# A change to a kernel

A Trainium2 kernel in raw Bass for eight cores. Each change is traced through the code before it is run; then its result is given, and at the end why.

## The inputs

From the reference program:

~~~python
D_MODEL = 2048
BATCH = 2
SEQ = 4096
DEPTH = 1
ATTN_WIDTH = D_MODEL // 2
ATTN_HEAD_DIM = 128
N_ATTN_HEADS = ATTN_WIDTH // ATTN_HEAD_DIM
SSM_WIDTH = D_MODEL - ATTN_WIDTH
SSM_HEAD_DIM = 64
N_SSM_HEADS = SSM_WIDTH // SSM_HEAD_DIM
N_SSM_GROUPS = 2
SSM_HEADS_PER_GROUP = N_SSM_HEADS // N_SSM_GROUPS
D_STATE = 128
SSM_CONV = 4
SSM_CHUNK = 256
SSM_CONV_CH = SSM_WIDTH + 2 * N_SSM_GROUPS * D_STATE
MOBA_BLOCK = 256
MOBA_TOPK = 3
MOBA_Q_CHUNK = 32
REL_BUCKETS = 32
REL_MAX_DIST = 128
FFN_DIM = 5632
FFN_CONV = 3
IN_COLS = 3 * ATTN_WIDTH + 2 * SSM_WIDTH + 2 * N_SSM_GROUPS * D_STATE + N_SSM_HEADS
EPS = 1e-6
def setup_inputs(seed: int = 0) -> dict:
    key = jax.random.key(seed)
    ks = jax.random.split(key, 24)
    f32 = jnp.float32
    nrm = lambda k, shape, sc: jax.random.normal(k, shape, f32) * sc
    dt0 = jnp.exp(jax.random.uniform(ks[10], (DEPTH, N_SSM_HEADS), f32)
                  * (math.log(0.1) - math.log(0.001)) + math.log(0.001))
    return {
        'x': nrm(ks[0], (BATCH, SEQ, D_MODEL), 1.0),
        'c': nrm(ks[1], (BATCH, D_MODEL), 1.0),
        'w_ada': nrm(ks[2], (DEPTH, D_MODEL, 6 * D_MODEL), 0.5 * D_MODEL ** -0.5),
        'b_ada': nrm(ks[3], (DEPTH, 6 * D_MODEL), 0.01),
        'norm_mix_g': 1.0 + nrm(ks[4], (DEPTH, D_MODEL), 0.05),
        'w_in': nrm(ks[5], (DEPTH, D_MODEL, IN_COLS), D_MODEL ** -0.5),
        'rel_bias': nrm(ks[6], (REL_BUCKETS, N_ATTN_HEADS), 0.2),
        'attn_norm_g': 1.0 + nrm(ks[7], (DEPTH, ATTN_WIDTH), 0.05),
        'conv_ssm_w': nrm(ks[8], (DEPTH, SSM_CONV, SSM_CONV_CH), SSM_CONV ** -0.5),
        'conv_ssm_b': nrm(ks[9], (DEPTH, SSM_CONV_CH), 0.01),
        'dt_bias': dt0 + jnp.log(-jnp.expm1(-dt0)),
        'a_log': jnp.log(jax.random.uniform(ks[11], (DEPTH, N_SSM_HEADS), f32, 1.0, 16.0)),
        'd_skip': 1.0 + nrm(ks[12], (DEPTH, N_SSM_HEADS), 0.1),
        'ssm_norm_g': 1.0 + nrm(ks[13], (DEPTH, SSM_WIDTH), 0.05),
        'w_out': nrm(ks[14], (DEPTH, ATTN_WIDTH + SSM_WIDTH, D_MODEL), (ATTN_WIDTH + SSM_WIDTH) ** -0.5),
        'norm_ffn_g': 1.0 + nrm(ks[15], (DEPTH, D_MODEL), 0.05),
        'w_up': nrm(ks[16], (DEPTH, D_MODEL, 2 * FFN_DIM), D_MODEL ** -0.5),
        'conv_ffn_w': nrm(ks[17], (DEPTH, FFN_CONV, 2 * FFN_DIM), FFN_CONV ** -0.5),
        'conv_ffn_b': nrm(ks[18], (DEPTH, 2 * FFN_DIM), 0.01),
        'w_down': nrm(ks[19], (DEPTH, FFN_DIM, D_MODEL), FFN_DIM ** -0.5),
        'final_norm_g': 1.0 + nrm(ks[20], (D_MODEL,), 0.05),
    }
~~~

## The kernel

This version passes the check below. Parts that the changes do not touch are left out, as marked.

~~~python
import numpy as np
import concourse.bass as bass
import concourse.mybir as mybir
from concourse.bass_utils import run_bass_kernel_spmd
F32 = mybir.dt.float32
BF16 = mybir.dt.bfloat16
AF = mybir.ActivationFunctionType
ALU = mybir.AluOpType
AX = mybir.AxisListType
D = 2048
NT = 32
OWN0 = 23
NOWN = 9
FFN = 5632
NCT = 44
EPS = 1e-6
# ... lines 17 to 23 left out
class Steps:
    def __init__(self, nc, label, names):
        self.sem = nc.alloc_semaphore(label)
        self.names = list(names)
        self.index = {k: i for i, k in enumerate(self.names)}
        assert len(self.index) == len(self.names), label
        self.given = 0
    def step(self, *name):
        assert self.names[self.given % len(self.names)] == name, (name, self.names[self.given % len(self.names)])
        self.given += 1
        return 1
    def at(self, name, i=0):
        return self.sem, i * len(self.names) + self.index[name] + 1
class Banks:
    def __init__(self, names, banks):
        self.names, self.banks = list(names), list(banks)
        self.index = {k: i for i, k in enumerate(self.names)}
    def at(self, name, i=0):
        return self.banks[(i * len(self.names) + self.index[name]) % len(self.banks)]
    def before(self, name, i=0):
        n = i * len(self.names) + self.index[name] - len(self.banks)
        return (self.names[n % len(self.names)], n // len(self.names)) if n >= 0 else None
class Loads:
    def __init__(self, nc, label, slots):
        self.sems = [nc.alloc_semaphore("%s%d" % (label, i)) for i in range(slots)]
        self.slots = slots
    def sem(self, n):
        return self.sems[n % self.slots]
    def landed(self, n):
        return self.sems[n % self.slots], 16 * (n // self.slots + 1)
class Plan:
    def __init__(self, nc, off, end):
        self.nc, self.off, self.end = nc, off, end
    def tile(self, name, cols, dtype):
        size = cols * (4 if dtype == F32 else 2)
        t = self.nc.alloc_sbuf_tensor_at(name, [128, cols], dtype, offset=self.off)
        self.off += (size + 31) // 32 * 32
        assert self.off <= self.end, (name, self.off)
        return t[:, :]
def build_nc():
    nc = bass.Bass("TRN2", target_bir_lowering=False)
    def din(name, shape):
        return nc.dram_tensor(name, list(shape), F32, kind="ExternalInput").ap()
    xl = din("xl", [4096, D])
    smalls = din("smalls", [128, 560])
    consts = din("consts", [128, 512])
    eall_d = din("eall", [16, 2048])
    w_ada = din("w_ada", [D, 6 * D])
    b_ada = din("b_ada", [1, 6 * D])
    vecs = din("vecs", [3, D])
    w_in = din("w_in", [D, IN_COLS])
# ... lines 75 to 98 stand in the diff
    c_arr = sm[:, 48:64]
    dtb = sm[:, 64:80]
    alog = sm[:, 80:96]
    dsk = sm[:, 96:112]
    rb31 = sm[:, 112:120]
    gcat = sm[:, 120:136]
    cw_ssm = sm[:, 136:184]
    cb_ssm = sm[:, 184:196]
# ... lines 107 to 112 stand in the diff
    mk5 = M.tile("mk5", 80, F32)
    ssq_a = M.tile("ssq_a", NOWN * 8, F32)
    ssq_s = M.tile("ssq_s", NOWN * 4, F32)
    junk = M.tile("junk", 256, BF16)
    stat = M.tile("stat", 16, F32)
    base0 = M.off
    fence = nc.alloc_semaphore("fence")
    def meet(e, n):
        e.drain().then_inc(fence, 1)
        e.wait_ge(fence, 5 * n)
    def bcast(src_row):
        return src_row.partition_broadcast(128)[:, 0, :]
    e32 = M.tile("e32", 2048, F32)
    M.off = base0
    NWA = 6
    M.off = base0 + 8192
    wA = [M.tile("wA%d" % i, 2048, F32) for i in range(NWA)]
    mrow = M.tile("mrow", 2048, F32)
    consts_in = nc.alloc_semaphore("consts_in")
# ... lines 132 to 134 left out
    wa_mm = nc.alloc_semaphore("wa_mm")
    brow_in = nc.alloc_semaphore("brow_in")
    mod_add = nc.alloc_semaphore("mod_add")
    modv_out = nc.alloc_semaphore("modv_out")
# ... lines 139 to 144 left out
        sp.dma_start(out=cst, in_=consts[:, :]).then_inc(consts_in, 16)
        sp.dma_start(out=sm, in_=smalls[:, :]).then_inc(consts_in, 16)
        sp.dma_start(out=e32[0:16, :], in_=eall_d[:, :]).then_inc(consts_in, 16)
# ... lines 148 to 154 left out
    def ada_act(act):
# ... lines 156 to 158 left out
        for m in range(6):
# ... lines 160 to 162 left out
            act.dma_start(out=modv[m:m + 1, :], in_=mrow[0:1, :]).then_inc(modv_out, 16)
    def ada_pe(pe):
        pe.wait_ge(*set_a.at(("silu",)))
        for m in range(6):
            for k in range(16):
                n = m * 16 + k
                pe.wait_ge(*wa_in.landed(n))
                for c in range(4):
                    if k == 0 and m > 0:
                        pe.wait_ge(mod_add, 4 * (m - 1) + c + 1)
                    mm = pe.matmul(PS[ACC[c]][0:1, :], sc_silu[:, k:k + 1], wA[n % NWA][:, c * 512:(c + 1) * 512], start=(k == 0), stop=(k == 15))
                mm.then_inc(wa_mm, 1)
    def ada_dve(dve):
        dve.wait_ge(consts_in, 48)
        dve.tensor_copy(out=ident16, in_=ident32).then_inc(set_v.sem, set_v.step("ident"))
        dve.tensor_copy(out=eall16[0:16, :], in_=e32[0:16, :]).then_inc(set_v.sem, set_v.step("eall"))
        dve.wait_ge(*set_a.at(("aexp",)))
        dve.tensor_scalar(out=a_neg, in0=a_neg, scalar1=-1.0, scalar2=None, op0=ALU.mult).then_inc(set_v.sem, set_v.step("aneg"))
# ... lines 181 to 187 left out
        for m in range(6):
            dve.wait_ge(brow_in, 16 * (m + 1))
            dve.wait_ge(wa_mm, 16 * (m + 1))
            for c in range(4):
                dve.tensor_tensor(out=mrow[0:1, c * 512:(c + 1) * 512], in0=PS[ACC[c]][0:1, :], in1=mrow[0:1, c * 512:(c + 1) * 512], op=ALU.add).then_inc(mod_add, 1)
    M.off = base0
# ... lines 194 to 202 left out
    mod_in = nc.alloc_semaphore("mod_in")
    gs_ready = nc.alloc_semaphore("gs_ready")
# ... lines 205 to 208 left out
    def norm_sp(sp):
        sp.dma_start(out=xt[0], in_=bcast(vecs[0:1, :])).then_inc(x_in.sem(0), 16)
        sp.dma_start(out=gs_m, in_=bcast(modv[1:2, :])).then_inc(mod_in, 16)
        sp.dma_start(out=sh_m, in_=bcast(modv[0:1, :])).then_inc(mod_in, 16)
        sp.dma_start(out=xt[1], in_=xl_t[0]).then_inc(x_in.sem(1), 16)
# ... lines 214 to 219 left out
    def norm_act(act):
        for t in range(NT):
            x = xt[(t + 1) % 2]
            act.wait_ge(*x_in.landed(t + 1))
            if t > 0:
                act.wait_ge(*nrm_v.at(("mean",), t - 1))
            act.activation(out=junkbig, in_=x, func=AF.Square, accum_out=stat[:, 0:1]).then_inc(nrm_a.sem, nrm_a.step("sq"))
            act.wait_ge(*nrm_v.at(("mean",), t))
            act.activation(out=stat[:, 1:2], in_=stat[:, 1:2], func=AF.Sqrt).then_inc(nrm_a.sem, nrm_a.step("sqrt"))
            act.wait_ge(*nrm_p.at(("T", 0), t))
            pv = PS[nrm_b.at(("T", 0), t)][:, :].bitcast(BF16).rearrange("p (k t) -> p k t", k=8)
            act.activation(out=hTv[:, 0:8, t * 128:(t + 1) * 128], in_=pv, func=AF.Copy).then_inc(nrm_a.sem, nrm_a.step("ev"))
    def norm_dve(dve):
        dve.wait_ge(*x_in.landed(0))
        dve.wait_ge(mod_in, 32)
        dve.scalar_tensor_tensor(out=gs_m, in0=gs_m, scalar=1.0, in1=xt[0], op0=ALU.add, op1=ALU.mult).then_inc(gs_ready, 1)
        dve.wait_ge(gs_ready, 1)
        for t in range(NT):
            x = xt[(t + 1) % 2]
            dve.wait_ge(*nrm_a.at(("sq",), t))
            if t > 0:
                dve.wait_ge(*nrm_v.at(("xg",), t - 1))
            dve.tensor_scalar(out=stat[:, 1:2], in0=stat[:, 0:1], scalar1=1.0 / D, scalar2=EPS, op0=ALU.mult, op1=ALU.add).then_inc(nrm_v.sem, nrm_v.step("mean"))
            dve.wait_ge(*nrm_a.at(("sqrt",), t))
            dve.reciprocal(out=stat[:, 1:2], in_=stat[:, 1:2]).then_inc(nrm_v.sem, nrm_v.step("rec"))
# ... lines 245 to 254 left out
            dve.tensor_copy(out=hTv[:, 8:16, t * 128:(t + 1) * 128], in_=pv).then_inc(nrm_v.sem, nrm_v.step("ev"))
    def norm_pe(pe):
        for t in range(NT):
            pe.wait_ge(*nrm_v.at(("h16",), t))
            for half in range(2):
# ... lines 260 to 263 left out
                for kk in range(8):
                    kc = half * 8 + kk
                    mm = pe.transpose(pv[:, kk, :], h16[t % 2][:, kc * 128:(kc + 1) * 128], ident16)
                mm.then_inc(nrm_p.sem, nrm_p.step("T", half))
    M.off = baseB
# ... lines 269 to 277 left out
    PT = [M.tile("PT%d" % i, 512, BF16) for i in range(2)]
# ... lines 279 to 292 left out
    pe_names = [("K", tc) for tc in range(8)] + [("V", tg) for tg in range(8)] + [("Q", ci) for ci in range(3)]
# ... lines 294 to 296 left out
    act_names = [("wv",)] + [("k", tc) for tc in range(8)] + [("q", ci) for ci in range(3)]
    dve_names = [("wk",), ("wq",)] + [("ks", tc) for tc in range(8)] + [("v", tg) for tg in range(8)] + [("q16", ci) for ci in range(3)]
# ... lines 299 to 344 left out
    def heads_pe(pe):
# ... lines 346 to 350 left out
        for h in range(8):
            pe.wait_ge(*hd_v.at(("wk",), h))
            for tc in range(8):
                ps = take(("K", tc), h)
                for kc in range(16):
                    mm = pe.matmul(ps[:, :], wkv[:, kc, :], hTv[:, kc, tc * 512:(tc + 1) * 512], start=(kc == 0), stop=(kc == 15))
                mm.then_inc(hd_p.sem, hd_p.step("K", tc))
            pe.wait_ge(*hd_a.at(("wv",), h))
            for tg in range(8):
                ps = take(("V", tg), h)
                for tt in range(4):
                    t = tg * 4 + tt
                    for kc in range(16):
                        mm = pe.matmul(ps[:, tt * 128:(tt + 1) * 128], hTv[:, kc, t * 128:(t + 1) * 128], wvv[:, kc, :], start=(kc == 0), stop=(kc == 15))
                mm.then_inc(hd_p.sem, hd_p.step("V", tg))
            pe.wait_ge(*hd_v.at(("wq",), h))
            for ci, (qt0, nq) in enumerate(CHUNKS):
                ps = take(("Q", ci), h)
                W = nq * 128
                for kc in range(16):
                    mm = pe.matmul(ps[:, 0:W], wqv[:, kc, :], hTv[:, kc, qt0 * 128:qt0 * 128 + W], start=(kc == 0), stop=(kc == 15))
# ... lines 372 to 383 left out
            for ci, (qt0, nq) in enumerate(CHUNKS):
                W = nq * 128
                c0 = (qt0 - OWN0) * 128
                def scores(kt):
                    ps = take(("S", ci, kt), h)
# ... lines 389 to 396 left out
                for kt in range(NKT[ci]):
# ... lines 398 to 402 left out
                    for j in range(nq):
                        qblk = (qt0 + j) // 2
                        if kb <= qblk:
                            mm = pe.matmul(PS[ACC[j]][:, 0:129], PT[sl][:, j * 128:(j + 1) * 128], Vv[:, kt, 0:129], start=(kt == 0), stop=(kt == 2 * qblk + 1))
                    mm.then_inc(hd_p.sem, hd_p.step("PV", ci, kt))
    def heads_act(act):
        for h in range(8):
# ... lines 410 to 416 left out
            for ci, (qt0, nq) in enumerate(CHUNKS):
                W = nq * 128
# ... lines 419 to 421 left out
            for ci, (qt0, nq) in enumerate(CHUNKS):
                W = nq * 128
# ... lines 424 to 444 left out
                    act.activation(out=junk[:, 0:128], in_=osb[n % 2], func=AF.Square, accum_out=ssq_a[:, qi * 8 + h:qi * 8 + h + 1]).then_inc(hd_a.sem, hd_a.step("sq", ci, j))
# ... lines 446 to 448 left out
    def heads_dve(dve):
        dve.memset(Vv[:, :, 128:130], 1.0).then_inc(ones_set, 1)
        for h in range(8):
# ... lines 452 to 465 left out
            for ci, (qt0, nq) in enumerate(CHUNKS):
                W = nq * 128
# ... lines 468 to 488 left out
            for ci, (qt0, nq) in enumerate(CHUNKS):
                W = nq * 128
# ... lines 491 to 507 left out
    M.off = baseB
    wst2 = M.tile("wst2", 2048, F32)
    M.off = baseB
# ... lines 511 to 514 left out
    M.off = baseB + 8192
# ... lines 516 to 552 left out
    pe_names, act_names, bank_names = [], [], []
    dve_names = [("w", i) for i in range(7)] + [("s0",)] + [("u0", u) for u in range(4)]
# ... lines 555 to 623 left out
    def ssd_pe(pe):
        for hg in range(4):
# ... lines 626 to 634 left out
            for what, tc, *more in ssd_walk():
                db = tc % 2
                if what == "MM":
                    for u in range(4 if tc >= 5 else 3):
                        ps = take(("M", tc, u))
                        for kc in range(16):
                            mm = pe.matmul(ps[:, :], wsrc[u][:, kc, :], hTv[:, kc, tc * 512:(tc + 1) * 512], start=(kc == 0), stop=(kc == 15))
                        mm.then_inc(sd_p.sem, sd_p.step("M", tc, u))
                elif what == "CV":
# ... lines 644 to 646 left out
                    ps = take(("X", tc, u))
                    pe.wait_ge(*sd_a.at(("s", tc, u), hg))
                    for tt in range(4):
                        if u < 2:
                            mm = pe.transpose(ps[:, tt * 128:(tt + 1) * 128], xhT[:, tt * 128:(tt + 1) * 128], ident32)
                        else:
                            mm = pe.transpose(ps[:, 0:256].bitcast(BF16)[:, tt * 128:(tt + 1) * 128], BT16[db][:, tt * 128:(tt + 1) * 128], ident16)
                    mm.then_inc(sd_p.sem, sd_p.step("X", tc, u))
                elif what == "Z":
                    for tt in range(4):
# ... lines 657 to 660 left out
                        for kc in range(16):
                            mm = pe.matmul(PS[7][:, lo:260], hTv[:, kc, t * 128:(t + 1) * 128], wzdv[:, kc, lo:260], start=(kc == 0), stop=(kc == 15))
# ... lines 663 to 670 left out
                elif what == "D":
                    for half in range(2):
                        ps = take(("D", tc, half))
# ... lines 674 to 676 left out
                        for c in range(2):
                            tt = 2 * half + c
                            mm = pe.matmul(ps[:, c * 256:(c + 1) * 256], Btok[db][:, tt * 128:(tt + 1) * 128], Xd[:, tt * 256:(tt + 1) * 256], start=True, stop=True)
                        mm.then_inc(sd_p.sem, sd_p.step("D", tc, half))
                else:
                    tt = more[0]
                    so = tt % 2
                    ps = take(("O", tc, tt))
# ... lines 685 to 689 left out
                    for r in range(4):
                        mm = pe.matmul(PS[4 + so][:, r * 128:(r + 1) * 128], lhsD4s[so][:, r * 128:(r + 1) * 128], tri, start=True, stop=True)
                    mm.then_inc(sd_p.sem, sd_p.step("L", tc, tt))
                    pe.wait_ge(*sd_v.at(("mt", tc, tt), hg))
                    for r in range(4):
                        mm = pe.matmul(PS[6][:, r * 64:(r + 1) * 64], MT4s[so][:, r * 128:(r + 1) * 128], xh16[db][:, tt * 256 + r * 64:tt * 256 + (r + 1) * 64], start=True, stop=True)
# ... lines 696 to 708 left out
                        act.activation(out=ubuf[u][:, 4:516], in_=PS[sd_b.at(("M", tc, u), hg)][:, :], func=AF.Copy).then_inc(sd_a.sem, sd_a.step("u", tc, u))
# ... lines 710 to 720 left out
                        act.activation(out=xh16[db].rearrange("p (t c) -> p t c", t=4)[:, :, u * 128:(u + 1) * 128], in_=PS[sd_b.at(("X", tc, u), hg)][:, :].rearrange("p (t c) -> p t c", t=4), func=AF.Copy).then_inc(sd_a.sem, sd_a.step("x", tc, u))
# ... lines 722 to 786 left out
                        dve.tensor_copy(out=Btok[db], in_=PS[sd_b.at(("X", tc, 2), hg)][:, 0:256].bitcast(BF16)).then_inc(sd_v.sem, sd_v.step("bt", tc))
# ... lines 788 to 815 left out
                        dve.tensor_tensor(out=S32, in0=S32, in1=PS[sd_b.at(("D", tc, tt // 2), hg)][:, c:c + 256], op=ALU.add).then_inc(sd_v.sem, sd_v.step("sa", tc, tt))
# ... lines 817 to 826 left out
                    dve.tensor_tensor(out=Gm, in0=pso[:, 256:384], in1=tri, op=ALU.mult).then_inc(sd_v.sem, sd_v.step("gm", tc, tt))
# ... lines 828 to 845 left out
    regH = regX + NCT * 512 * 4
    M.off = regH
# ... lines 848 to 850 left out
    M.off = regX
# ... lines 852 to 856 left out
    M.off = regR
# ... lines 858 to 888 left out
        sp.dma_start(out=gate_m, in_=bcast(modv[2:3, :])).then_inc(mod4_in, 16)
        sp.dma_start(out=xr, in_=bcast(vecs[1:2, :])).then_inc(mod4_in, 16)
        sp.dma_start(out=gs_f, in_=bcast(modv[4:5, :])).then_inc(mod4_in, 16)
        sp.dma_start(out=sh_f, in_=bcast(modv[3:4, :])).then_inc(mod4_in, 16)
# ... lines 893 to 916 left out
            act.activation(out=junkC, in_=xr, func=AF.Square, accum_out=st4[:, 0:1]).then_inc(mx_a.sem, mx_a.step("sq"))
            act.wait_ge(*mx_v.at(("mean",), qi))
            act.activation(out=st4[:, 1:2], in_=st4[:, 1:2], func=AF.Sqrt).then_inc(mx_a.sem, mx_a.step("sqrt"))
# ... lines 920 to 923 left out
    def mix_dve(dve):
# ... lines 925 to 930 left out
        for qi in range(NOWN):
# ... lines 932 to 939 left out
            dve.reciprocal(out=rs[:, 0:3], in_=rs[:, 0:3]).then_inc(mx_v.sem, mx_v.step("rec"))
# ... lines 941 to 951 left out
            for dc in range(4):
                dve.wait_ge(*mx_p.at(("O", dc), qi))
                dve.tensor_tensor(out=Y[:, dc * 512:(dc + 1) * 512], in0=PS[ACC[dc]][:, :], in1=gate_m[:, dc * 512:(dc + 1) * 512], op=ALU.mult).then_inc(mx_v.sem, mx_v.step("gm", dc))
            dve.wait_ge(*mx_v.at(("gm", 3), qi))
            dve.wait_ge(xr_in, 16 * (qi + 1))
            dve.tensor_tensor(out=xr, in0=xr, in1=Y, op=ALU.add).then_inc(mx_v.sem, mx_v.step("xa"))
            dve.wait_ge(*mx_a.at(("sq",), qi))
            dve.tensor_scalar(out=st4[:, 1:2], in0=st4[:, 0:1], scalar1=1.0 / D, scalar2=EPS, op0=ALU.mult, op1=ALU.add).then_inc(mx_v.sem, mx_v.step("mean"))
            dve.wait_ge(*mx_a.at(("sqrt",), qi))
            dve.reciprocal(out=st4[:, 1:2], in_=st4[:, 1:2]).then_inc(mx_v.sem, mx_v.step("rec2"))
            dve.wait_ge(*mx_v.at(("rec2",), qi))
            dve.tensor_tensor(out=st4[:, 1:2], in0=st4[:, 1:2], in1=vtile[:, t:t + 1], op=ALU.mult).then_inc(mx_v.sem, mx_v.step("val"))
# ... lines 964 to 966 left out
            dve.scalar_tensor_tensor(out=xr, in0=xr, scalar=st4[:, 1:2], in1=gs_f, op0=ALU.mult, op1=ALU.mult).then_inc(mx_v.sem, mx_v.step("xg"))
# ... lines 968 to 970 left out
            dve.scalar_tensor_tensor(out=h2_16, in0=sh_f, scalar=vtile[:, t:t + 1], in1=xr, op0=ALU.mult, op1=ALU.add).then_inc(mx_v.sem, mx_v.step("h2"))
# ... lines 972 to 974 left out
    def mix_pe(pe):
        def turn(name, src, qi):
            for half in range(2):
# ... lines 978 to 981 left out
                for kk in range(8):
                    kc = half * 8 + kk
                    mm = pe.transpose(pv[:, kk, :], src[:, kc * 128:(kc + 1) * 128], ident16)
                mm.then_inc(mx_p.sem, mx_p.step(name, half))
        pe.wait_ge(wo_a, 8)
        pe.wait_ge(wo_v, 8)
        for qi in range(NOWN):
# ... lines 989 to 992 left out
            for dc in range(4):
                if qi > 0:
                    pe.wait_ge(*mx_v.at(("gm", dc), qi - 1))
                for kc in range(16):
                    mm = pe.matmul(PS[ACC[dc]][:, :], mxTv[:, kc, :], wo16v[:, kc, dc * 512:(dc + 1) * 512], start=(kc == 0), stop=(kc == 15))
                mm.then_inc(mx_p.sem, mx_p.step("O", dc))
            pe.wait_ge(*mx_v.at(("h2",), qi))
            turn("HT", h2_16, qi)
    M.off = regX
    aT = M.tile("aT", NCT * 1024, BF16)
    aTv = aT.rearrange("p (c t) -> p c t", c=NCT)
    assert M.off == regH
    M.off = regR
# ... lines 1006 to 1010 left out
    up_c = nc.alloc_semaphore("up_c")
# ... lines 1012 to 1017 left out
        for ct in range(NCT):
# ... lines 1019 to 1026 left out
    def up_pool(pool):
        for ct in range(NCT):
            pool.wait_ge(*wu_in[1].landed(ct))
# ... lines 1030 to 1032 left out
    def up_act(act):
        for ct in range(NCT):
            act.wait_ge(*wu_in[0].landed(ct))
            if ct >= 2:
                act.wait_ge(*up_p.at(("U", 0, 2), ct - 2))
            act.activation(out=wu16[ct % 2][0], in_=wu32[ct % 2][0], func=AF.Copy).then_inc(up_a.sem, up_a.step("cg"))
            for gv in range(2):
                if ct > 0:
                    act.wait_ge(*up_v.at(("c", gv, 2), ct - 1))
                for part in range(3):
                    act.wait_ge(*up_p.at(("U", gv, part), ct))
                    ps = PS[up_b.at(("U", gv, part), ct)]
                    if part == 0:
                        act.activation(out=ub2[gv][:, 0:2], in_=ps[:, 126:128], func=AF.Copy).then_inc(up_a.sem, up_a.step("u", gv, part))
                    else:
                        lo = 2 + (part - 1) * 512
                        act.activation(out=ub2[gv][:, lo:lo + 512], in_=ps[:, :], func=AF.Copy).then_inc(up_a.sem, up_a.step("u", gv, part))
            act.wait_ge(*up_v.at(("c", 0, 2), ct))
            act.activation(out=cv2[0], in_=cv2[0], func=AF.Silu).then_inc(up_a.sem, up_a.step("si"))
    def up_dve(dve):
        for ct in range(NCT):
            for gv in range(2):
# ... lines 1055 to 1058 left out
                dve.tensor_scalar(out=cv2[gv], in0=ub2[gv][:, 2:1026], scalar1=cwf[:, i * 3 + 2:i * 3 + 3], scalar2=cbf[:, i:i + 1], op0=ALU.mult, op1=ALU.add).then_inc(up_v.sem, up_v.step("c", gv, 0))
                for jj in range(1, 3):
                    dve.wait_ge(*up_v.at(("c", gv, jj - 1), ct))
                    dve.scalar_tensor_tensor(out=cv2[gv], in0=ub2[gv][:, 2 - jj:1026 - jj], scalar=cwf[:, i * 3 + 2 - jj:i * 3 + 3 - jj], in1=cv2[gv], op0=ALU.mult, op1=ALU.add).then_inc(up_v.sem, up_v.step("c", gv, jj))
            dve.wait_ge(*up_a.at(("si",), ct))
            dve.wait_ge(*up_v.at(("c", 1, 2), ct))
            dve.tensor_tensor(out=aTv[:, ct, :], in0=cv2[0], in1=cv2[1], op=ALU.mult).then_inc(up_v.sem, up_v.step("m"))
    def up_pe(pe):
        for ct in range(NCT):
            for gv in range(2):
                if gv == 0:
                    pe.wait_ge(*up_a.at(("cg",), ct))
                else:
                    pe.wait_ge(up_c, ct + 1)
                wv = wu16[ct % 2][gv].rearrange("p (k c) -> p k c", k=16)
                for part, (lo, hi) in enumerate(PARTS):
                    was = up_b.before(("U", gv, part), ct)
                    if was:
                        pe.wait_ge(*up_a.at(("u",) + was[0][1:], was[1]))
                    ps = PS[up_b.at(("U", gv, part), ct)]
                    for kc in range(16):
# ... lines 1080 to 1215 stand in the diff
            ada_sp(sp)
            meet(sp, 1)
            norm_sp(sp)
            meet(sp, 2)
            heads_sp(sp)
            meet(sp, 3)
            ssd_sp(sp)
            meet(sp, 7)
            mix_sp(sp)
            meet(sp, 8)
# ... lines 1226 to 1233 stand in the diff
            meet(act, 1)
            norm_act(act)
            meet(act, 2)
            heads_act(act)
            meet(act, 3)
            ssd_act(act)
            meet(act, 7)
            mix_act(act)
            meet(act, 8)
# ... lines 1243 to 1250 stand in the diff
            meet(dve, 1)
            norm_dve(dve)
            meet(dve, 2)
            heads_dve(dve)
            meet(dve, 3)
            ssd_dve(dve)
            meet(dve, 7)
            mix_dve(dve)
            meet(dve, 8)
# ... lines 1260 to 1267 stand in the diff
                meet(pool, n)
# ... lines 1269 to 1276 stand in the diff
            meet(pe, 1)
            norm_pe(pe)
            meet(pe, 2)
            heads_pe(pe)
            meet(pe, 3)
            ssd_pe(pe)
            meet(pe, 7)
            mix_pe(pe)
            meet(pe, 8)
# ... lines 1286 to 1292 stand in the diff
    max_exact = 16
    nf = np.maximum(n, max_exact).astype(np.float32)
    large = max_exact + (np.log(nf / max_exact) / np.float32(np.log(128 / max_exact)) * (32 - max_exact)).astype(np.int32)
    large = np.minimum(large, 31)
    return np.where(n < max_exact, n, large)
_NC_CACHE = {}
def kernel(x, c, w_ada, b_ada, norm_mix_g, w_in, rel_bias, attn_norm_g, conv_ssm_w, conv_ssm_b,
           dt_bias, a_log, d_skip, ssm_norm_g, w_out, norm_ffn_g, w_up, conv_ffn_w, conv_ffn_b,
           w_down, final_norm_g):
    if "nc" not in _NC_CACHE:
        _NC_CACHE["nc"] = build_nc()
    nc = _NC_CACHE["nc"]
    in_maps = prep_inputs(x, c, w_ada, b_ada, norm_mix_g, w_in, rel_bias, attn_norm_g, conv_ssm_w, conv_ssm_b,
                          dt_bias, a_log, d_skip, ssm_norm_g, w_out, norm_ffn_g, w_up, conv_ffn_w, conv_ffn_b,
                          w_down, final_norm_g)
    res = run_bass_kernel_spmd(nc, in_maps, core_ids=list(range(8)))
    out = np.zeros((2, 4096, D), np.float32)
# ... lines 1310 to 1313 left out
def prep_inputs(x, c, w_ada, b_ada, norm_mix_g, w_in, rel_bias, attn_norm_g, conv_ssm_w, conv_ssm_b,
# ... lines 1315 to 1331 left out
    for oi, off in enumerate(OFFS):
        dist = off + qq - kk
        bk = rel_bucket_np(dist)
        for h in range(8):
            btiles[h, oi] = np.where(dist >= 0, rb[bk, h], f(NEG))
    sm_common = np.zeros((128, 560), f)
    sm_common[:, 64:80] = np.asarray(dt_bias, f)[0][None, :]
    sm_common[:, 80:96] = np.asarray(a_log, f)[0][None, :]
    sm_common[:, 96:112] = np.asarray(d_skip, f)[0][None, :]
    sm_common[:, 112:120] = rb[31][None, :]
    gc = np.concatenate([np.asarray(attn_norm_g, f)[0], np.asarray(ssm_norm_g, f)[0]])
    sm_common[:, 120:136] = gc.reshape(16, 128).T
    cw = np.asarray(conv_ssm_w, f)[0]
    sm_common[:, 136:184] = cw.reshape(4, 12, 128).transpose(2, 1, 0).reshape(128, 48)
    sm_common[:, 184:196] = np.asarray(conv_ssm_b, f)[0].reshape(12, 128).T
    cf = np.asarray(conv_ffn_w, f)[0]
    sm_common[:, 196:460] = cf.reshape(3, 88, 128).transpose(2, 1, 0).reshape(128, 264)
    sm_common[:, 460:548] = np.asarray(conv_ffn_b, f)[0].reshape(88, 128).T
    vecs = np.stack([np.asarray(norm_mix_g, f)[0], np.asarray(norm_ffn_g, f)[0], np.asarray(final_norm_g, f)])
    shared = {
        "consts": consts, "eall": eall, "w_ada": np.ascontiguousarray(np.asarray(w_ada, f)[0]),
# ... lines 1353 to 1359 stand in the diff
        b, j = core // 4, core % 4
        npad = (3 - j) * 1024
        xl = np.zeros((4096, D), f)
        xl[npad:] = x[b, :(j + 1) * 1024]
        sm = sm_common.copy()
        sm[:, 0:32] = (np.arange(32) * 128 >= npad).astype(f)[None, :]
        sm[:, 32:48] = np.where(np.arange(16) * 256 >= npad, f(0), f(-1e30))[None, :]
        sm[:, 48:64] = np.asarray(c, f)[b].reshape(128, 16)
        d = dict(shared)
        d["xl"] = xl
        d["smalls"] = sm
        in_maps.append(d)
    return in_maps
~~~

## The check

Each version is built for the chip and then run in the instruction-level simulator with its race detector on. The run must end, and the outputs must be finite and agree with the reference within bounds. A version can fail by a data race, a semaphore race, a deadlock, NaN or inf, wrong values, a read of memory that it has not written, or a refusal by the build. The simulator fills memory that was never written with NaN and refuses most reads of bytes that still belong to an earlier tile. The race detector takes semaphore waits and drains, with what follows from them, as order. Queue order serves between TensorE's matmuls and transposes, except in the row-tile case below; on another engine it does not order a compute instruction's write after an earlier compute instruction's read, whatever the distance. It also counts as data races, when nothing orders them, two engines on one PSUM bank and 32-partition quadrant, reads included; two matmuls from different row tiles of one tiling mode into one bank and quadrant; and two Pool instructions in which different Q7 cores both read or both write the same 16 partitions, the cores being counted from each operand's start partition. A wait on an engine's compute instruction covers its earlier compute instructions. Most reads of SBUF or PSUM bytes last written under another tensor's name are refused, padding included.

## Change 1, to the kernel above

~~~diff
--- before.py
+++ after.py
@@ -75,24 +75,23 @@
     btiles = din("btiles", [8, 5, 128, 512])
     w_out = din("w_out", [D, D])
     w_up = din("w_up", [D, 2 * FFN])
-    w_down = din("w_down", [FFN, D])
+    w_down = din("w_down", [88, 128, 1024])
     y_out = nc.dram_tensor("y", [1024, D], F32, kind="ExternalOutput").ap()
     modv = nc.dram_tensor("modv", [6, D], F32).ap()
     ymix = nc.dram_tensor("ymix", [NOWN * 128, D], F32).ap()
     xmid = nc.dram_tensor("xmid", [1024, D], F32).ap()
-    ffsc = nc.dram_tensor("ffsc", [1024, D], F32).ap()
     xl_t = xl.rearrange("(t p) d -> t p d", p=128)
     w_ada_v = w_ada.rearrange("(p k) n -> p k n", k=16)
     w_in_v = w_in.rearrange("(k p) n -> p k n", p=128)
     w_out_v = w_out.rearrange("(k p) n -> p k n", p=128)
     w_up_v = w_up.rearrange("(k p) n -> p k n", p=128)
-    w_down_v = w_down.rearrange("(c p) n -> p c n", p=128)
-    ffsc_v = ffsc.rearrange("(t p) d -> p t d", p=128)
     PS = [nc.alloc_psum_tensor("ps%d" % i, [128, 512], F32) for i in range(8)]
     ACC = [3, 4, 5, 6]
     M = Plan(nc, (nc.sbuf_base + 31) // 32 * 32, nc.sbuf_usable_end)
+    cst_off = M.off
     cst = M.tile("cst", 512, F32)
     ident32, tri, umat, ones32 = cst[:, 0:128], cst[:, 128:256], cst[:, 256:384], cst[:, 384:512]
+    sm_off = M.off
     sm = M.tile("sm", 560, F32)
     vtile = sm[:, 0:32]
     validneg = sm[:, 32:48]
@@ -107,6 +106,7 @@
     cwf = sm[:, 196:460]
     cbf = sm[:, 460:548]
     ident16 = M.tile("ident16", 128, BF16)
+    eall_off = M.off
     eall16 = M.tile("eall16", 2048, BF16)
     sc_silu = M.tile("sc_silu", 16, F32)
     a_neg = M.tile("a_neg", 16, F32)
@@ -1080,136 +1080,178 @@
                         mm = pe.matmul(ps[:, 0:hi - lo], wv[:, kc, :], h2Tv[:, kc, lo:hi], start=(kc == 0), stop=(kc == 15))
                     mm.then_inc(up_p.sem, up_p.step("U", gv, part))
     M.off = regH
-    wd32 = [M.tile("wd32%d" % i, NCT * 128, F32) for i in range(2)]
-    wd16 = [M.tile("wd16%d" % i, NCT * 128, BF16) for i in range(2)]
-    ffT = [M.tile("ffT%d" % i, 512, F32) for i in range(2)]
-    ftok = [M.tile("ftok%d" % i, 512, F32) for i in range(2)]
-    wd_in = Loads(nc, "wd_in", 2)
-    ff_out = Loads(nc, "ff_out", 2)
+    xf = M.tile("xf", 8 * 1536, F32)
+    xfv = xf.rearrange("p (t d) -> p t d", t=8)
+    NWD = 22
+    wd16 = [M.tile("wd16%d" % i, 1024, BF16) for i in range(NWD)]
+    stg_off = M.off
+    wd32 = [M.tile("wd32%d" % i, 1024, F32) for i in range(3)]
+    xm_ = [M.tile("xm%d" % i, 512, F32) for i in range(2)]
+    st2 = M.tile("st2", 48, F32)
+    M.off = stg_off
+    fng = M.tile("fng", 2048, F32)
+    M.off = eall_off
+    gch = [M.tile("gch%d" % i, 512, F32) for i in range(2)]
+    M.off = cst_off
+    x3b = M.tile("x3b", 512, F32)
+    M.off = sm_off
+    junkD = M.tile("junkD", 512, BF16)
+    x3 = [x3b, gch[0]]
+    ssum, smean, srec = st2[:, 32:33], st2[:, 33:34], st2[:, 34:35]
+    wd_in = Loads(nc, "wd_in", 3)
+    xm_in = Loads(nc, "xm_in", 2)
+    gch_in = Loads(nc, "gch_in", 2)
+    fng_in = nc.alloc_semaphore("fng_in")
+    y3_out = Loads(nc, "y3_out", 2)
+    yx_out = nc.alloc_semaphore("yx_out")
     dn_c = nc.alloc_semaphore("dn_c")
-    dn_p = Steps(nc, "dn_p", [("D", 0), ("T", 0), ("D", 1), ("T", 1)])
-    dn_a = Steps(nc, "dn_a", [("cd",), ("f", 0), ("f", 1)])
-    dn_v = Steps(nc, "dn_v", [("t", 0), ("f",), ("t", 1)])
-    dn_b = Banks([("D", 0), ("D", 1)], [0, 1, 2])
-    def cast_done(dt):
-        return dn_a.at(("cd",), dt // 2) if dt % 2 == 0 else (dn_c, dt // 2 + 1)
-    def ff_copied(n):
-        return dn_a.at(("f", n // 2 % 2), n // 4) if n % 2 == 0 else dn_v.at(("f",), n // 2)
+    dn_f = Steps(nc, "dn_f", [("fn", t) for t in range(8)])
+    pe_names = []
+    for dc in range(3):
+        pe_names += [("w", dc, i) for i in range(NWD - 1)] + [("b", dc, t) for t in range(8)]
+    pe_names += [("b", 3, t) for t in range(8)]
+    act_names, dve_names = [], []
+    for dc in range(3):
+        act_names += [("ev", dc, t) for t in (1, 3, 5, 7)] + [("sq", dc, t) for t in range(8)]
+        dve_names += [("ev", dc, t) for t in (0, 2, 4, 6)]
+        for t in range(8):
+            dve_names += ([("gm", dc, t)] if t % 2 else []) + [("a", dc, t)]
+    for t in range(8):
+        act_names += [("sq", 3, t), ("sqrt", t), ("y", t)]
+        dve_names += [("gm", 3, t), ("a", 3, t), ("sum", t), ("mean", t), ("rec", t), ("y", t)]
+    dn_p = Steps(nc, "dn_p", pe_names)
+    dn_a = Steps(nc, "dn_a", act_names)
+    dn_v = Steps(nc, "dn_v", dve_names)
+    def dn_load(sp, n):
+        if n >= 3:
+            sp.wait_ge(dn_c, n - 2)
+        sp.dma_start(out=wd32[n % 3], in_=w_down[n]).then_inc(wd_in.sem(n), 16)
     def down_sp(sp):
-        for dt in range(16):
-            if dt >= 2:
-                sp.wait_ge(*cast_done(dt - 2))
-            sp.dma_start(out=wd32[dt % 2].rearrange("p (c n) -> p c n", c=NCT), in_=w_down_v[:, :, dt * 128:(dt + 1) * 128]).then_inc(wd_in.sem(dt), 16)
+        for dc in range(2):
+            sp.dma_start(out=gch[dc], in_=bcast(modv[5:6, dc * 512:(dc + 1) * 512])).then_inc(gch_in.sem(dc), 16)
+        for n in range(4 * NWD):
+            dn_load(sp, n)
+            if n == 2 * NWD:
+                sp.wait_ge(*dn_v.at(("gm", 0, 7)))
+                sp.dma_start(out=gch[0], in_=bcast(modv[5:6, 1024:1536])).then_inc(gch_in.sem(2), 16)
+            if n == 3 * NWD:
+                sp.wait_ge(*dn_v.at(("gm", 1, 7)))
+                sp.dma_start(out=gch[1], in_=bcast(modv[5:6, 1536:2048])).then_inc(gch_in.sem(3), 16)
+        sp.wait_ge(dn_c, 4 * NWD)
+        sp.dma_start(out=fng, in_=bcast(vecs[2:3, :])).then_inc(fng_in, 16)
+        for t in range(8):
+            sp.wait_ge(*dn_v.at(("y", t)))
+            sp.dma_start(out=y_out[t * 128:(t + 1) * 128, 1536:2048], in_=x3[t % 2]).then_inc(y3_out.sem(t), 16)
+            sp.wait_ge(*dn_a.at(("y", t)))
+            sp.dma_start(out=y_out[t * 128:(t + 1) * 128, 0:1536], in_=xfv[:, t, :]).then_inc(yx_out, 16)
+        sp.wait_ge(*y3_out.landed(6))
+        sp.wait_ge(*y3_out.landed(7))
+        sp.wait_ge(yx_out, 16 * 8)
     def down_pool(pool):
-        for dt in range(1, 16, 2):
-            pool.wait_ge(*wd_in.landed(dt))
-            if dt >= 2:
-                pool.wait_ge(*dn_p.at(("D", 1), dt - 2))
-            pool.tensor_copy(out=wd16[1], in_=wd32[1]).then_inc(dn_c, 1)
+        for n in range(4 * NWD):
+            dc, i = n // NWD, n % NWD
+            pool.wait_ge(*wd_in.landed(n))
+            if dc > 0:
+                pool.wait_ge(*dn_p.at(("w", dc - 1, i) if i < NWD - 1 else ("b", dc - 1, 7)))
+            pool.tensor_copy(out=wd16[i], in_=wd32[n % 3]).then_inc(dn_c, 1)
+        pool.wait_ge(fng_in, 16)
+        for t in range(8):
+            pool.wait_ge(*dn_v.at(("a", 2, t)))
+            pool.wait_ge(*dn_a.at(("sq", 2, t)))
+            pool.tensor_tensor(out=xfv[:, t, :], in0=xfv[:, t, :], in1=fng[:, 0:1536], op=ALU.mult).then_inc(dn_f.sem, dn_f.step("fn", t))
+    def emptied_d(dc, t):
+        return (dn_a if t % 2 else dn_v).at(("ev", dc, t))
     def down_pe(pe):
-        for dt in range(16):
-            pe.wait_ge(*cast_done(dt))
-            wdv = wd16[dt % 2].rearrange("p (c n) -> p c n", c=NCT)
-            for half in range(2):
-                n = dt * 2 + half
-                if n >= 3:
-                    pe.wait_ge(*ff_copied(n - 3))
-                ps = PS[dn_b.at(("D", half), dt)]
-                for ct in range(NCT):
-                    mm = pe.matmul(ps[:, :], wdv[:, ct, :], aTv[:, ct, half * 512:(half + 1) * 512], start=(ct == 0), stop=(ct == NCT - 1))
-                mm.then_inc(dn_p.sem, dn_p.step("D", half))
-                pe.wait_ge(*ff_copied(n))
-                if n >= 4:
-                    pe.wait_ge(*dn_v.at(("t", (n - 4) % 2), (n - 4) // 2))
-                for tt in range(4):
-                    mm = pe.transpose(PS[ACC[n % 4]][:, tt * 128:(tt + 1) * 128], ffT[n % 2][:, tt * 128:(tt + 1) * 128], ident32)
-                mm.then_inc(dn_p.sem, dn_p.step("T", half))
+        def mac(t, ct, **flags):
+            return pe.matmul(PS[t][:, :], aTv[:, ct, t * 128:(t + 1) * 128], wd16[ct // 2][:, ct % 2 * 512:(ct % 2 + 1) * 512], **flags)
+        for dc in range(3):
+            for ct in range(NCT):
+                if ct % 2 == 0:
+                    pe.wait_ge(dn_c, dc * NWD + ct // 2 + 1)
+                for t in range(8):
+                    if dc > 0 and ct == 0:
+                        pe.wait_ge(*emptied_d(dc - 1, t))
+                    mm = mac(t, ct, start=(ct == 0), stop=(ct == NCT - 1))
+                    if ct == NCT - 1:
+                        mm.then_inc(dn_p.sem, dn_p.step("b", dc, t))
+                if ct % 2 == 1 and ct < NCT - 1:
+                    mm.then_inc(dn_p.sem, dn_p.step("w", dc, ct // 2))
+        for t in range(8):
+            pe.wait_ge(*emptied_d(2, t))
+            for ct in range(NCT):
+                if t == 0 and ct % 2 == 0:
+                    pe.wait_ge(dn_c, 3 * NWD + ct // 2 + 1)
+                mm = mac(t, ct, start=(ct == 0), stop=(ct == NCT - 1))
+            mm.then_inc(dn_p.sem, dn_p.step("b", 3, t))
     def down_act(act):
-        for dt in range(16):
-            if dt % 2 == 0:
-                act.wait_ge(*wd_in.landed(dt))
-                if dt >= 2:
-                    act.wait_ge(*dn_p.at(("D", 1), dt - 2))
-                act.activation(out=wd16[0], in_=wd32[0], func=AF.Copy).then_inc(dn_a.sem, dn_a.step("cd"))
-            for half in range(2):
-                n = dt * 2 + half
-                if half == 0:
-                    act.wait_ge(*dn_p.at(("D", 0), dt))
-                    if dt > 0:
-                        act.wait_ge(*dn_p.at(("T", 0), dt - 1))
-                    act.activation(out=ffT[0], in_=PS[dn_b.at(("D", 0), dt)][:, :], func=AF.Copy).then_inc(dn_a.sem, dn_a.step("f", dt % 2))
-                act.wait_ge(*dn_v.at(("t", half), dt))
-                act.dma_start(out=ffsc_v[:, half * 4:(half + 1) * 4, dt * 128:(dt + 1) * 128], in_=ftok[n % 2].rearrange("p (t d) -> p t d", t=4)).then_inc(ff_out.sem(n), 16)
-        act.wait_ge(*ff_out.landed(30))
-        act.wait_ge(*ff_out.landed(31))
+        def xm_load(n):
+            dc, t = n // 8, n % 8
+            if n >= 2:
+                act.wait_ge(*dn_v.at(("a", (n - 2) // 8, (n - 2) % 8)))
+            act.dma_start(out=xm_[n % 2], in_=xmid[t * 128:(t + 1) * 128, dc * 512:(dc + 1) * 512]).then_inc(xm_in.sem(n), 16)
+        xm_load(0)
+        xm_load(1)
+        for dc in range(3):
+            for t in (1, 3, 5, 7):
+                act.wait_ge(*dn_p.at(("b", dc, t)))
+                act.activation(out=xfv[:, t, dc * 512:(dc + 1) * 512], in_=PS[t][:, :], func=AF.Copy).then_inc(dn_a.sem, dn_a.step("ev", dc, t))
+            for t in range(8):
+                xm_load(dc * 8 + t + 2)
+                act.wait_ge(*dn_v.at(("a", dc, t)))
+                if dc > 0 or t > 0:
+                    act.wait_ge(*dn_a.at(("sq", dc, t - 1) if t > 0 else ("sq", dc - 1, 7)))
+                act.activation(out=junkD, in_=xfv[:, t, dc * 512:(dc + 1) * 512], func=AF.Square, accum_out=st2[:, t * 4 + dc:t * 4 + dc + 1]).then_inc(dn_a.sem, dn_a.step("sq", dc, t))
+        for t in range(8):
+            if t < 6:
+                xm_load(24 + t + 2)
+            act.wait_ge(*dn_v.at(("a", 3, t)))
+            act.wait_ge(*dn_a.at(("y", t - 1) if t > 0 else ("sq", 2, 7)))
+            act.activation(out=junkD, in_=x3[t % 2], func=AF.Square, accum_out=st2[:, t * 4 + 3:t * 4 + 4]).then_inc(dn_a.sem, dn_a.step("sq", 3, t))
+            act.wait_ge(*dn_v.at(("mean", t)))
+            act.activation(out=smean, in_=smean, func=AF.Sqrt).then_inc(dn_a.sem, dn_a.step("sqrt", t))
+            act.wait_ge(*dn_v.at(("rec", t)))
+            act.wait_ge(*dn_f.at(("fn", t)))
+            act.activation(out=xfv[:, t, :], in_=xfv[:, t, :], func=AF.Copy, scale=srec).then_inc(dn_a.sem, dn_a.step("y", t))
     def down_dve(dve):
-        for dt in range(16):
-            for half in range(2):
-                n = dt * 2 + half
-                if half == 1:
-                    dve.wait_ge(*dn_p.at(("D", 1), dt))
-                    if dt > 0:
-                        dve.wait_ge(*dn_p.at(("T", 1), dt - 1))
-                    dve.tensor_copy(out=ffT[1], in_=PS[dn_b.at(("D", 1), dt)][:, :]).then_inc(dn_v.sem, dn_v.step("f"))
-                dve.wait_ge(*dn_p.at(("T", half), dt))
-                if n >= 2:
-                    dve.wait_ge(*ff_out.landed(n - 2))
-                dve.tensor_copy(out=ftok[n % 2], in_=PS[ACC[n % 4]][:, :]).then_inc(dn_v.sem, dn_v.step("t", half))
-    M.off = regH
-    fft_ = [M.tile("fft%d" % i, 2048, F32) for i in range(2)]
-    xm_ = [M.tile("xm%d" % i, 2048, F32) for i in range(2)]
-    gate_f = M.tile("gate_f", 2048, F32)
-    fng = M.tile("fng", 2048, F32)
-    st2 = M.tile("st2", 16, F32)
-    mod7_in = nc.alloc_semaphore("mod7_in")
-    fin_in = Loads(nc, "fin_in", 2)
-    xm_in = Loads(nc, "xm_in", 2)
-    y_done = Loads(nc, "y_done", 2)
-    fn_g = nc.alloc_semaphore("fn_g")
-    fn_a = Steps(nc, "fn_a", [("sq",), ("sqrt",)])
-    fn_v = Steps(nc, "fn_v", [("xa",), ("mean",), ("rec",), ("y",)])
-    def fin_sp(sp):
-        sp.dma_start(out=gate_f, in_=bcast(modv[5:6, :])).then_inc(mod7_in, 16)
-        sp.dma_start(out=fng, in_=bcast(vecs[2:3, :])).then_inc(mod7_in, 16)
-        for tok in range(8):
-            if tok >= 2:
-                sp.wait_ge(*fn_a.at(("sq",), tok - 2))
-            sp.dma_start(out=fft_[tok % 2], in_=ffsc[tok * 128:(tok + 1) * 128, :]).then_inc(fin_in.sem(tok), 16)
-            if tok >= 2:
-                sp.wait_ge(*y_done.landed(tok - 2))
-            sp.dma_start(out=xm_[tok % 2], in_=xmid[tok * 128:(tok + 1) * 128, :]).then_inc(xm_in.sem(tok), 16)
-    def fin_pool(pool):
-        pool.wait_ge(mod7_in, 32)
-        for tok in range(8):
-            pool.wait_ge(*fin_in.landed(tok))
-            pool.tensor_tensor(out=fft_[tok % 2], in0=fft_[tok % 2], in1=gate_f, op=ALU.mult).then_inc(fn_g, 1)
-    def fin_dve(dve):
-        dve.wait_ge(mod7_in, 32)
-        for tok in range(8):
-            xm, ff = xm_[tok % 2], fft_[tok % 2]
-            dve.wait_ge(*xm_in.landed(tok))
-            dve.wait_ge(fn_g, tok + 1)
-            dve.tensor_tensor(out=xm, in0=xm, in1=ff, op=ALU.add).then_inc(fn_v.sem, fn_v.step("xa"))
-            dve.wait_ge(*fn_a.at(("sq",), tok))
-            if tok > 0:
-                dve.wait_ge(*fn_v.at(("y",), tok - 1))
-            dve.tensor_scalar(out=st2[:, 1:2], in0=st2[:, 0:1], scalar1=1.0 / D, scalar2=EPS, op0=ALU.mult, op1=ALU.add).then_inc(fn_v.sem, fn_v.step("mean"))
-            dve.wait_ge(*fn_a.at(("sqrt",), tok))
-            dve.reciprocal(out=st2[:, 1:2], in_=st2[:, 1:2]).then_inc(fn_v.sem, fn_v.step("rec"))
-            dve.wait_ge(*fn_v.at(("rec",), tok))
-            dve.scalar_tensor_tensor(out=xm, in0=xm, scalar=st2[:, 1:2], in1=fng, op0=ALU.mult, op1=ALU.mult).then_inc(fn_v.sem, fn_v.step("y"))
-    def fin_act(act):
-        for tok in range(8):
-            act.wait_ge(*fn_v.at(("xa",), tok))
-            if tok > 0:
-                act.wait_ge(*fn_v.at(("mean",), tok - 1))
-            act.activation(out=fft_[tok % 2], in_=xm_[tok % 2], func=AF.Square, accum_out=st2[:, 0:1]).then_inc(fn_a.sem, fn_a.step("sq"))
-            act.wait_ge(*fn_v.at(("mean",), tok))
-            act.activation(out=st2[:, 1:2], in_=st2[:, 1:2], func=AF.Sqrt).then_inc(fn_a.sem, fn_a.step("sqrt"))
-            act.wait_ge(*fn_v.at(("y",), tok))
-            act.dma_start(out=y_out[tok * 128:(tok + 1) * 128, :], in_=xm_[tok % 2]).then_inc(y_done.sem(tok), 16)
-        act.wait_ge(*y_done.landed(6))
-        act.wait_ge(*y_done.landed(7))
+        for dc in range(3):
+            g = gch[dc % 2]
+            dve.wait_ge(*gch_in.landed(dc))
+            for t in (0, 2, 4, 6):
+                dve.wait_ge(*dn_p.at(("b", dc, t)))
+                dve.tensor_tensor(out=xfv[:, t, dc * 512:(dc + 1) * 512], in0=PS[t][:, :], in1=g, op=ALU.mult).then_inc(dn_v.sem, dn_v.step("ev", dc, t))
+            for t in range(8):
+                n = dc * 8 + t
+                x = xfv[:, t, dc * 512:(dc + 1) * 512]
+                if t % 2:
+                    dve.wait_ge(*dn_a.at(("ev", dc, t)))
+                    dve.tensor_tensor(out=x, in0=x, in1=g, op=ALU.mult).then_inc(dn_v.sem, dn_v.step("gm", dc, t))
+                    dve.wait_ge(*dn_v.at(("gm", dc, t)))
+                else:
+                    dve.wait_ge(*dn_v.at(("ev", dc, t)))
+                dve.wait_ge(*xm_in.landed(n))
+                dve.tensor_tensor(out=x, in0=x, in1=xm_[n % 2], op=ALU.add).then_inc(dn_v.sem, dn_v.step("a", dc, t))
+        dve.wait_ge(*gch_in.landed(3))
+        for t in range(8):
+            n = 24 + t
+            x = x3[t % 2]
+            dve.wait_ge(*dn_p.at(("b", 3, t)))
+            if t >= 2:
+                dve.wait_ge(*y3_out.landed(t - 2))
+            dve.tensor_tensor(out=x, in0=PS[t][:, :], in1=gch[1], op=ALU.mult).then_inc(dn_v.sem, dn_v.step("gm", 3, t))
+            dve.wait_ge(*dn_v.at(("gm", 3, t)))
+            dve.wait_ge(*xm_in.landed(n))
+            dve.tensor_tensor(out=x, in0=x, in1=xm_[n % 2], op=ALU.add).then_inc(dn_v.sem, dn_v.step("a", 3, t))
+            dve.wait_ge(*dn_a.at(("sq", 3, t)))
+            dve.tensor_reduce(out=ssum, in_=st2[:, t * 4:t * 4 + 4], axis=AX.X, op=ALU.add).then_inc(dn_v.sem, dn_v.step("sum", t))
+            dve.wait_ge(*dn_v.at(("sum", t)))
+            dve.tensor_scalar(out=smean, in0=ssum, scalar1=1.0 / D, scalar2=EPS, op0=ALU.mult, op1=ALU.add).then_inc(dn_v.sem, dn_v.step("mean", t))
+            dve.wait_ge(*dn_a.at(("sqrt", t)))
+            if t > 0:
+                dve.wait_ge(*dn_a.at(("y", t - 1)))
+            dve.reciprocal(out=srec, in_=smean).then_inc(dn_v.sem, dn_v.step("rec", t))
+            dve.wait_ge(*dn_v.at(("rec", t)))
+            dve.wait_ge(fng_in, 16)
+            dve.scalar_tensor_tensor(out=x, in0=x, scalar=srec, in1=fng[:, 1536:2048], op0=ALU.mult, op1=ALU.mult).then_inc(dn_v.sem, dn_v.step("y", t))
     with nc.Block() as block:
         @block.sync
         def _(sp):
@@ -1226,8 +1268,6 @@
             up_sp(sp)
             meet(sp, 9)
             down_sp(sp)
-            meet(sp, 10)
-            fin_sp(sp)
         @block.scalar
         def _(act):
             ada_act(act)
@@ -1243,8 +1283,6 @@
             up_act(act)
             meet(act, 9)
             down_act(act)
-            meet(act, 10)
-            fin_act(act)
         @block.vector
         def _(dve):
             ada_dve(dve)
@@ -1260,8 +1298,6 @@
             up_dve(dve)
             meet(dve, 9)
             down_dve(dve)
-            meet(dve, 10)
-            fin_dve(dve)
         @block.gpsimd
         def _(pool):
             for n in range(1, 9):
@@ -1269,8 +1305,6 @@
             up_pool(pool)
             meet(pool, 9)
             down_pool(pool)
-            meet(pool, 10)
-            fin_pool(pool)
         @block.tensor
         def _(pe):
             ada_pe(pe)
@@ -1286,7 +1320,6 @@
             up_pe(pe)
             meet(pe, 9)
             down_pe(pe)
-            meet(pe, 10)
     return nc
 def rel_bucket_np(dist):
     n = np.maximum(dist, 0)
@@ -1353,7 +1386,7 @@
         "b_ada": np.ascontiguousarray(np.asarray(b_ada, f)), "vecs": vecs,
         "w_in": np.ascontiguousarray(np.asarray(w_in, f)[0]), "btiles": btiles,
         "w_out": np.ascontiguousarray(np.asarray(w_out, f)[0]), "w_up": np.ascontiguousarray(np.asarray(w_up, f)[0]),
-        "w_down": np.ascontiguousarray(np.asarray(w_down, f)[0]),
+        "w_down": np.ascontiguousarray(np.asarray(w_down, f)[0].reshape(22, 2, 128, 4, 512).transpose(3, 0, 2, 1, 4)).reshape(88, 128, 1024),
     }
     in_maps = []
     for core in range(8):
~~~

### Trace

1. The diff, hunk by hunk.
 - `w_down` becomes `[88, 128, 1024]`; `ffsc` and the two rearranged views go. `cst_off`, `sm_off`, `eall_off` record offsets.
 - The down and final phases become one: tiles `xf`, 22 of `wd16`, 3 of `wd32`, 2 of `xm_`, `st2`. `fng` lies over the `wd32` area, `gch` over `eall16`, `x3b` over `cst`, `junkD` over `sm`. There are new semaphores and Steps lists, and all eight PSUM banks are used.
 - Each engine block loses `meet(.., 10)` and, except PE, its `fin_` call.
 - The host reshapes `w_down`.

2. Space. From regH: `xf` 8*1536*4 = 49152, `wd16` 22*2048 = 45056, `wd32` 3*4096 = 12288, `xm_` 4096, `st2` 192; total 110784. The old phases took 75776 and 98368. Below regH lie `aT` at 90112 and the fixed tiles: 2048 + 2240 + 256 + 4096 + 64 + 64 + 320 + 288 + 160 + 512 + 64 = 10112. If `regX` is `base0`, the end is 211008 past the aligned start. The Trainium skill's SBUF page gives about 208 KiB usable, 212992, which leaves 1984 less whatever `sbuf_base` takes. The definition of `regX` and the value of `sbuf_base` are not printed, so this total cannot be formed exactly. It remains a residual doubt, not a finding.

3. Overlays. `gch` takes 2*2048 = 4096 bytes, exactly `eall16`. `x3b` takes 2048, exactly `cst`. `junkD` takes 1024 of 2240 in `sm`. `fng` takes 8192, exactly `wd32[0]` and `wd32[1]`, and leaves `xm_` and `st2` alone. Does anything after `meet(.., 9)` still read the covered names? The new functions use no `ident32`, `cwf`, `vtile` or `eall16`. Each new name is written before its read: `gch` by DMA, `x3b` by `("gm", 3, 0)`; `junkD` is never read.

4. Host layout. `reshape(22, 2, 128, 4, 512).transpose(3, 0, 2, 1, 4)` gives [dc, i, p, j, 512], so slice n = dc*22 + i holds rows i*256 + j*128 + p. PE reads `wd16[ct // 2][:, ct % 2 * 512 ...]`, which makes ct = 2i + j. For ct = 43, i = 21 and j = 1: rows 5504 to 5631, the last. The stationary operand is 128 channels by 128 tokens, so the output is tokens by 512 columns in one bank.

5. Step names. PE in dc 0: at ct 1 it gives w 0, at ct 41 w 20, at ct 43 b 0 to b 7. The list has 21 w entries and 8 b entries. ACT gives ev 1, 3, 5, 7, then sq 0 to 7; DVE gives ev 0, 2, 4, 6, then gm on odd t and a on every t. The tails match too: sq, sqrt, y on ACT and gm, a, sum, mean, rec, y on DVE. No builder assertion fires.

6. Weight ring. Load 3 waits `dn_c` 1, cast 0 done; load 44 waits 42, cast 41 done; load 87 waits 85, cast 84 done. Each slot's semaphore is awaited by Pool before the slot's next load, so no two in-flight loads share one. Cast 22 waits w(0,0), whose increment sits on t = 7 of ct = 1, after all sixteen matmuls that read `wd16[0]`. Cast 43 waits b(0,7). PE waits `dn_c` 1 for ct 0, 23 at dc 1, 88 for ct 42 of the last pass. Only t = 0 waits there, and later t follow it on PE.

7. Can SP block the ring? After load 44 SP waits gm(0,7). That needs pass 0, loads 0 to 21, plus ACT's ev and the xm loads, none of which needs a later load. After load 66 it waits gm(1,7), needing loads to 43, already issued. The wait on 88 needs cast 87, which needs b(2,7); pass 2 uses loads 44 to 65. There is no cycle.

8. PSUM. Pass 1 at ct 0 waits `emptied_d(0, t)` before bank t: DVE for even t, ACT for odd. Readers and writer are ordered per bank, and DVE and ACT read different banks. In the last pass bank t waits ev(2,t), and DVE reads after b(3,t). Eight groups open at once lie in eight banks, so each `start` clears only its own bits.

9. `xm_` and gates. Load 2 waits a(0,0), load 8 waits a(0,6), load 31 (ACT t = 5) waits a(3,5). DVE a for n waited `xm_in.landed(n)`, so slot semaphores are also serial. Does DVE starve? a(0,2) needs load 2, issued by ACT at t = 0 once a(0,0) is done and before ACT's own wait. The gch[0] reload waits gm(0,7), which comes after every DVE read of it in pass 0; gch[1] likewise in pass 1.

10. `xf` ordering. Pool's fn(t) waits a(2,t) and sq(2,t), covering the DVE writes and ACT reads of all three slices. ACT's `("y", t)` waits fn(t) and rec(t), and through fn its own earlier Square reads, so queue order is not relied on. SP stores after y. `scale=srec` is a [128,1] per-partition pointer, which the skill's ScalarE page allows for ACTIVATE. Pool reads only SBUF. Each DVE instruction has one PSUM input at most.

11. Small scalars, t = 1. sum(1) overwrites `ssum` after DVE passed gm(3,1), an increment later than mean(0) and y(0). mean(1) overwrites `smean`, read by rec(0), whose increment was awaited. rec(1) overwrites `srec`, read by DVE y(0), covered by the gm(3,1) wait, and by ACT y(0), awaited directly. The reduce reads four `st2` columns after sq(3,t), which covers the ACT writes of dc 0 to 2.

12. `x3` slots. gm(3,1) writes gch[0], last read in pass 2 by DVE; the gm(3,0) wait covers those. gm(3,2) waits `y3_out.landed(0)`, and t = 7 waits landed(5). SP reaches store 1 only after ACT y(0), which needs rec(0) and fn(0), neither behind gm(3,3). Store t + 2 is issued after landed(t), so the two-slot semaphore is sound. `yx_out` is awaited only at its total of 128.

13. `fng` is loaded after `dn_c` 88, when every Pool read of `wd32` and every load is finished. Pool and DVE both wait `fng_in` 16. `junkD` overwrites are ordered by waits on the preceding sq, or on y(t - 1) after it.

14. Removed fences. Nothing follows the last phase. SP waits landed(6), landed(7) and 128, so every store is complete at the end. The mix stores of `xmid` and any name shared by left-out closures are not printed.

15. Weighing. No ordering fault or cycle appears, and the layout agrees. The riskiest new access is `fng` over the weight staging, closed by `sp.wait_ge(dn_c, 4 * NWD)`; next is `srec`'s reuse, closed by the wait on ACT y(t - 1) and gm(3,t). The doubt left is the space total, which would show as a build refusal. The forecast is a pass.

Verdict before the run: it passes the check (chance of passing: 83 in 100).

### Result

The version passed the check. It also gave the right result on a Trainium2 chip.

## Why change 1 passed

A near version failed with a semaphore race:

~~~text
SemaphoreRace: DVE (I-13381) waits for semaphore $163 y_done >= 32, which can be met by SP (I-920) (incremented it to 16), SP (I-922) (incremented it to 32) and also by SP (I-924) (incremented it to 48), SP (I-926) (incremented it to 64): on hardware the wait may pass after either.
~~~

From that version to this one:

~~~diff
--- before.py
+++ after.py
@@ -1103,5 +1103,6 @@
     gch_in = Loads(nc, "gch_in", 2)
     fng_in = nc.alloc_semaphore("fng_in")
-    y_done = nc.alloc_semaphore("y_done")
+    y3_out = Loads(nc, "y3_out", 2)
+    yx_out = nc.alloc_semaphore("yx_out")
     dn_c = nc.alloc_semaphore("dn_c")
     dn_f = Steps(nc, "dn_f", [("fn", t) for t in range(8)])
@@ -1141,8 +1142,10 @@
         for t in range(8):
             sp.wait_ge(*dn_v.at(("y", t)))
-            sp.dma_start(out=y_out[t * 128:(t + 1) * 128, 1536:2048], in_=x3[t % 2]).then_inc(y_done, 16)
+            sp.dma_start(out=y_out[t * 128:(t + 1) * 128, 1536:2048], in_=x3[t % 2]).then_inc(y3_out.sem(t), 16)
             sp.wait_ge(*dn_a.at(("y", t)))
-            sp.dma_start(out=y_out[t * 128:(t + 1) * 128, 0:1536], in_=xfv[:, t, :]).then_inc(y_done, 16)
-        sp.wait_ge(y_done, 16 * 16)
+            sp.dma_start(out=y_out[t * 128:(t + 1) * 128, 0:1536], in_=xfv[:, t, :]).then_inc(yx_out, 16)
+        sp.wait_ge(*y3_out.landed(6))
+        sp.wait_ge(*y3_out.landed(7))
+        sp.wait_ge(yx_out, 16 * 8)
     def down_pool(pool):
         for n in range(4 * NWD):
@@ -1234,5 +1237,5 @@
             dve.wait_ge(*dn_p.at(("b", 3, t)))
             if t >= 2:
-                dve.wait_ge(y_done, 16 * 2 * (t - 1))
+                dve.wait_ge(*y3_out.landed(t - 2))
             dve.tensor_tensor(out=x, in0=PS[t][:, :], in1=gch[1], op=ALU.mult).then_inc(dn_v.sem, dn_v.step("gm", 3, t))
             dve.wait_ge(*dn_v.at(("gm", 3, t)))
~~~

The easiest place to break is the reuse of `x3[t % 2]`: DVE overwrites it at t >= 2 while SP's store from it may still be reading. In the near version every store incremented one `y_done`, and DVE at t = 2 waited for `16 * 2 * (t - 1)` = 32, meant as both stores of t = 0. The message names those, I-920 and I-922, and also I-924 and I-926, likely the two stores of t = 1. SP issues those once `("y", 1)` on DVE and then `("y", 1)` on ACT are done, and nothing orders them after DVE's wait or after the increments it counts. The skill's DMA page states the rule: DMAs in flight on one semaphore can fill each other's count, so each in-flight slot needs its own.

Here the x3 stores use `y3_out.sem(t)` and DVE waits `y3_out.landed(t - 2)`. The next increment on that slot comes from store t, which SP issues only after `dn_v.at(("y", t))`, later on DVE than the wait. So only store t - 2 can meet it. The `xf` stores count on `yx_out`, awaited once, at its full 128. The result reports a right run on a chip as well; no chip run of the near version is shown.

The trace in hindsight. Step 12 decided it: "Store t + 2 is issued after landed(t), so the two-slot semaphore is sound", together with `yx_out` awaited only at its total. Step 15 ranked `fng` as riskiest, although the near version broke at the stores. Step 2 is false in "98368" for the old final phase: two `fft_` at 16384, two `xm_` at 16384, `gate_f` and `fng` at 8192 each and `st2` at 64 make 49216. Its new total, 110784, recounts correctly. The pass settles the space doubt of step 2, which rested on the left-out `regX` and the unprinted `sbuf_base`, and step 14's doubt over unprinted names as far as the check sees.

To carry over. When stores from a two-slot buffer gain an intermediate wait, check that every increment able to reach that count is either from an awaited store or ordered after the wait or after the increments it counts; a second stream of stores not so ordered needs its own semaphore.
